# Two-layer transformer trunk with rotary attention and seven-product down projections

A Trainium2 kernel in Tile, and a series of changes to it. Each change is traced through the code, then its result is given.

The kernel runs two layers over 256 tokens of width 1024, each a gated feed-forward, an attention mixer and a second feed-forward, and then a final norm. The float32 operands of the large products are split into a high and a low part, and TensorE adds high by high, high by low and low by high in PSUM. In a down projection the 22 blocks of the inner dimension form 11 pairs. A pair named in `sums` takes a seven-product scheme, whose right-hand sums come from DRAM tiles in `kept` or are added by VectorE in `load`; the last pairs are held back and finished quarter by quarter in `close`. Buffers are tagged tiles in SBUF, PSUM and DRAM, and the framework orders their readers and writers; `Agenda` and the `beside` tables hold calls and fix the order in which the code issues them.

## The inputs

The reference program's inputs, by name, type and shape:

~~~text
x: float32 [1, 256, 1024]
ffn1_norm: float32 [2, 1024]
ffn1_w_gate: float32 [2, 1024, 2816]
ffn1_w_up: float32 [2, 1024, 2816]
ffn1_w_down: float32 [2, 2816, 1024]
mix_norm: float32 [2, 1024]
ffn2_norm: float32 [2, 1024]
ffn2_w_gate: float32 [2, 1024, 2816]
ffn2_w_up: float32 [2, 1024, 2816]
ffn2_w_down: float32 [2, 2816, 1024]
a_w_qkv: float32 [1, 1024, 3072]
a_w_o: float32 [1, 1024, 1024]
kv_norm: float32 [1024]
kv_w: float32 [1024, 2048]
b_w_q: float32 [1, 1024, 1024]
b_w_o: float32 [1, 1024, 1024]
final_norm: float32 [1024]
~~~

## The kernel

This version passes the check below. Parts that the changes do not touch are left out, as marked.

~~~python
from contextlib import ExitStack
import numpy as np
import concourse.bass as bass
import concourse.tile as tile
from concourse import mybir
from concourse.masks import make_identity
from concourse._compat import with_exitstack
F32 = mybir.dt.float32
F32R = mybir.dt.float32r
AF = mybir.ActivationFunctionType
ALU = mybir.AluOpType
P = 128
S = 256
NT = S // P
D = 1024
KD = D // P
F = 2816
KF = F // P
H = 16
DH = 64
HG = 4
NG = H // HG
ROT = 16
HALF = ROT // 2
Q = 32
LEAD = 4
EPS = 1e-6
SCALE = DH ** -0.5
BIG = 1e30
GAINS = [("ffn1_norm", 0), ("mix_norm", 0), ("ffn2_norm", 0), ("kv_norm", None),
         ("ffn1_norm", 1), ("mix_norm", 1), ("ffn2_norm", 1)]
LAST_O = ("o", H // 2 - 1)
GX = len(GAINS) * KD
HOMES = ("mk", "gf", "qk", "qk", "pT", "kx6", "kx4", "kx2", "kx0")
# ... lines 35 to 56 left out
def trunk(ctx: ExitStack, tc: tile.TileContext, a: dict, out: bass.AP):
    nc = tc.nc
    PS = bass.MemoryType.PSUM
    const = ctx.enter_context(tc.tile_pool(name="const", bufs=1))
    rawp = ctx.enter_context(tc.tile_pool(name="rawp", bufs=5))
    wp = ctx.enter_context(tc.tile_pool(name="wp", bufs=7))
    xp = ctx.enter_context(tc.tile_pool(name="xp", bufs=1))
    ap_ = ctx.enter_context(tc.tile_pool(name="ap", bufs=22))
    ep = ctx.enter_context(tc.tile_pool(name="ep", bufs=5))
    pp = ctx.enter_context(tc.tile_pool(name="pp", bufs=2))
    sp = ctx.enter_context(tc.tile_pool(name="sp", bufs=4))
    accp = ctx.enter_context(tc.tile_pool(name="accp", bufs=5, space=PS))
    trp = ctx.enter_context(tc.tile_pool(name="trp", bufs=3, space=PS))
    aside = ctx.enter_context(tc.tile_pool(name="aside", bufs=1, space=bass.MemoryType.DRAM))
    def atile(shape, dt=F32, name="a"):
        return ap_.tile(shape, dt, tag="a", name=name)
    def acc(name):
        return accp.tile([P, 512], F32, tag="acc", name=name)
    def flat(ap):
        return ap.rearrange("p c n -> p (c n)")
    def parts_of(hi, lo, src, scale=1.0, later=None):
        def rest():
            if isinstance(scale, float):
                return first, nc.vector.tensor_sub(lo, src, hi.bitcast(F32))
            return first, nc.vector.scalar_tensor_tensor(lo, src, scale, hi.bitcast(F32), op0=ALU.mult, op1=ALU.subtract)
        first = nc.scalar.activation(hi, src, AF.Copy, scale=scale)
        (later or (lambda call: call()))(rest)
    def etile(name, dt=F32):
        return ep.tile([P, S], dt, tag="e", name=name)
    def trt(name):
        return trp.tile([P, 512], F32, tag="tr", name=name)
    both = const.tile([P, GX + KD * S], F32, name="gains_hT")
    gT, hT = both[:, :GX], both[:, GX:].rearrange("p (k s) -> p k s", s=S)
    def load_x(engine, k, end):
        cols = slice(GX + k * S if k else 0, GX + end * S)
        engine.dma_start(both[:, cols], a["gains_xT"][:, cols])
    early = rawp.tile([P, 2, 2, 512], F32, tag="raw", name="raw_0")
# ... lines 94 to 101 left out
    mean = const.tile([P, 1], F32, name="mean")
    nc.vector.memset(mean, 1.0 / D)
    expo = const.tile([P, 1], F32, name="expo")
    nc.vector.memset(expo, -0.5)
    def table(func, after):
        scrap = sp.tile([P, 1], F32, tag="scrap", name="scrap")
        nc.scalar.activation(scrap, after, func, scale=0.0)
    table(AF.Silu, expo)
    ident = const.tile([P, P], F32, name="ident")
    make_identity(nc, ident)
    blocks_mean = const.tile([P, P], F32, name="blocks_mean")
    same = const.tile([P, Q], F32, name="same")
# ... lines 114 to 119 left out
    rot = const.tile([P, NT, 2, ROT], F32, name="rot")
    def load_mask(i):
        mask = xp.tile([P, 3 * P], F32, tag="mk", name=f"mask_{i}")
        nc.sync.dma_start(mask, a["masks"][i])
        return mask
    marks, loads = {}, []
    def queued(p):
        stack = ExitStack()
        for ins in marks.get(p, ()):
            stack.enter_context(tc.issue_after(ins.ins))
        return stack
    def unit(name, k, n, srcs, behind=()):
        raw = rawp.tile([P, k, n], F32, tag="raw", name=f"raw_{name}")
# ... lines 133 to 136 left out
        for j in range(0, k, 1024 // n):
            kk = min(1024 // n, k - j)
            wh = wp.tile([P, kk, n], F32R, tag="wh", name=f"wh_{name}_{j}")
            wl = wp.tile([P, kk, n], F32R, tag="wl", name=f"wl_{name}_{j}")
# ... lines 141 to 147 left out
    def rows(w, k0, k, c0, n):
        return w[k0 * P:(k0 + k) * P, c0:c0 + n].rearrange("(k p) n -> p k n", p=P)
# ... lines 150 to 167 left out
    def gain(k, gi, name, tag="x"):
        if tag == "x":
            if k % 2 == 0:
                twos[name] = xp.tile([P, 2, 2, S], F32R, tag=f"xx{k // 2}", name=f"x_{name}_{k}")
            x = twos[name][:, k % 2]
        else:
            x = xp.tile([P, 2, S], F32R, tag=f"{tag}{k}", name=f"x_{name}_{k}")
# ... lines 175 to 177 left out
    def by_token(xs):
        return [lambda k, t=t: tuple(xs[k][:, i, t * P:(t + 1) * P] for i in range(2)) for t in range(NT)]
    class Norm:
        def __init__(self, gi, name):
            self.gi, self.name, self.x, self.late, self.col, self.row = gi, name, [], [], None, None
        def block(self, k):
            self.scale(k)
            self.square(k)
        def scale(self, k):
            self.x.append(gain(k, self.gi, self.name))
        def square(self, k):
            if k % 2:
                self.two_squares(k - 1)
        def two_squares(self, k):
# ... lines 192 to 197 left out
            if k == KD - 2:
                self.ss = sp.tile([P, S], F32, tag="ss", name=f"ss_{self.name}", bufs=1)
                nc.vector.tensor_add(self.ss, self.two[:, 0], self.two[:, 1])
        def finish(self):
# ... lines 202 to 204 left out
            v = sp.tile([P, NT], F32, tag="var", name=f"v_{self.name}")
            marks[self.name] = [nc.vector.tensor_scalar_add(v, ps[:, :NT], EPS)]
            r = sp.tile([P, NT], F32, tag="rms", name=f"c_{self.name}")
            nc.gpsimd.tensor_tensor(r, v, expo.to_broadcast([P, NT]), op=ALU.pow)
            self.col = [r[:, t:t + 1] for t in range(NT)]
        def fold(self):
            turned = etile(f"t_{self.name}")
            nc.vector.transpose(turned, self.ss)
            self.part = sp.tile([P, S // Q], F32, tag="part", name=f"part_{self.name}")
            nc.vector.tensor_reduce(self.part, turned.rearrange("p (c j) -> p c j", j=Q), axis=mybir.AxisListType.X,
                                    op=ALU.add)
        def gather(self):
            ps = trt(f"row_{self.name}")[:, :S // Q]
            nc.tensor.matmul(ps, blocks_mean, self.part, start=True, stop=True)
            v = sp.tile([P, S // Q], F32, tag="vars", name=f"w_{self.name}")
            marks[self.name] = [nc.vector.tensor_scalar_add(v, ps, EPS)]
            self.root = sp.tile([P, S // Q], F32, tag="root", name=f"d_{self.name}")
            nc.gpsimd.tensor_tensor(self.root, v, expo.to_broadcast([P, S // Q]), op=ALU.pow)
        def total(self):
            def small(n):
                return sp.tile([P, S // Q], F32, tag="small", name=f"{n}_{self.name}", bufs=6)
# ... lines 226 to 234 left out
        def rooted(self):
            self.root = sp.tile([P, S // Q], F32, tag="root", name=f"d_{self.name}")
            nc.gpsimd.tensor_tensor(self.root, self.var, expo.to_broadcast([P, S // Q]), op=ALU.pow)
        def columns(self):
            r = sp.tile([P, NT], F32, tag="rms", name=f"c_{self.name}")
# ... lines 240 to 243 left out
        def no_product(self):
            self.fold()
            self.total()
            self.rooted()
            self.columns()
        def halved(self):
            half = sp.tile([P, NT], F32, tag="half", name=f"h_{self.name}")
            for t in range(NT):
                nc.gpsimd.tensor_scalar(half[:, t:t + 1], self.col[t], 0.5, None, op0=ALU.mult)
            return [half[:, t:t + 1] for t in range(NT)]
        def spread(self):
            self.row = sp.tile([P, S], F32, tag="row", name=f"r_{self.name}", bufs=1)
            nc.vector.transpose(self.row.rearrange("p (c j) -> p c j", j=Q),
                                self.root.rearrange("p (c o) -> p c o", o=1).to_broadcast([P, S // Q, Q]))
        def xs(self):
            return by_token(self.x)
    class Agenda:
        def __init__(self):
            self.now, self.calls = 0.0, []
        def after(self, wait, call, *args):
            self.calls.append((self.now + wait, call, args))
            self.calls.sort(key=lambda c: c[0])
        def soon(self, call):
            self.after(0.7, call)
        def run_next(self):
            at, call, args = self.calls.pop(0)
            self.now = max(self.now, at)
            call(*args)
# ... lines 272 to 279 left out
    class Pieces:
        def __init__(self, specs, beside):
            self.specs, self.raws, self.parts, self.rest, self.behind = specs, [], [], [], None
            self.beside = list(beside)
        def load(self, u):
            while len(self.raws) <= min(u, len(self.specs) - 1):
                name, k, n, srcs = self.specs[len(self.raws)]
                raw = rawp.tile([P, k, n], F32, tag="raw", name=f"raw_{name}")
# ... lines 288 to 292 left out
        def split(self, i):
            end = 2 * len(self.specs)
            while len(self.parts) <= min(i, end - 1):
                m = len(self.parts)
                u, j = divmod(m, 2)
                self.load(u + 2)
                name, k, n, _ = self.specs[u]
                k //= 2
                raw = self.raws[u][:, j * k:j * k + k]
                wh, wl = [wp.tile([P, k, n], F32R, tag=tag, name=f"{tag}_{name}_{j}") for tag in ("wh", "wl")]
                nc.scalar.activation(wh, raw, AF.Copy)
                self.parts.append([(wh[:, r, :], wl[:, r, :]) for r in range(k)])
                self.rest.append(lambda wl=wl, raw=raw, wh=wh: nc.vector.tensor_sub(wl, raw, wh.bitcast(F32)))
                with queued(self.behind):
                    while len(self.rest) > (m < end - 1):
                        self.rest.pop(0)()
        def __getitem__(self, i):
            return self.get(i)
        def get(self, i, lead=LEAD):
            self.split(i + lead)
            return self.parts[i]
    def joined(ac, name, s=None):
        s = etile(f"j_{name}") if s is None else s
        nc.scalar.activation(s, ac[:, S:], AF.Copy)
        nc.vector.tensor_add(s, ac[:, :S], s)
        return s
# ... lines 319 to 327 left out
    def ffn_blocks(name, wg, wu, norm, first=None, beside=(), sums=None, queue=()):
        blocks, pairs, rest = [], {}, []
        def weights(f, n):
            j = 2 * f + 2 * (n == "u")
            return unit(f"{name}_{n}{f}", KD, S, [(None, rows(wu if n == "u" else wg, 0, KD, f * P, S))], queue[j:j + 2])
        def both(f, pair):
            acs = [acc(f"{name}_{n}{f}") for n in "gu"]
            cols = slice(f % 2 * P, (f % 2 + 1) * P)
            products_t(acs, [[(wh[:, cols], wl[:, cols]) for wh, wl in w] for w in pair], norm.x, True, True)
            return acs
        def four(f, pair):
            acs = [(trt if n == "u" and (i or f % 4) else acc)(f"{name}_{n}{f + i}") for n in "gu" for i in range(2)]
            cols = [slice(i * P, (i + 1) * P) for i in range(2)]
            products_t(acs, [[(wh[:, c], wl[:, c]) for wh, wl in w] for w in pair for c in cols], norm.x, True, True)
            return acs
        def close(f, gate, up, g=None, u=None):
            g = joined(gate, f"{name}_g{f}") if g is None else g
            nc.vector.tensor_mul(g, g, norm.row)
            nc.scalar.activation(g, g, AF.Silu)
            u = joined(up, f"{name}_u{f}") if u is None else u
            pair = f // 2
            if sums is not None and pair in sums:
                if f % 2 == 0:
                    pairs[pair] = atile([P, 2, S], name=f"act2_{name}_{f}")
                prod = pairs[pair][:, f % 2]
            else:
                prod = g
            nc.vector.tensor_mul(prod, g, u)
            x = atile([P, 2, S], F32R, name=f"act_{name}_{f}")
            parts_of(x[:, 0], x[:, 1], prod)
            while rest:
                rest.pop(0)()
            if prod is not g and f % 2:
                rest.extend(quarter_sums(pairs.pop(pair), *sums[pair], f"{name}_{f}"))
            blocks.append(x)
            latest.append(x)
# ... lines 364 to 375 left out
        def early_joined(f, acs):
            return (f, *acs, *[joined(ac, f"{name}_{n}{f}", atile([P, 2, S], name=f"j_{name}_{n}{f}")[:, 0])
                               for n, ac in zip("gu", acs)])
        def opening():
            acs = [[(trt if 2 * i + j < 3 else acc)(f"{name}_{n}{i}") for j, n in enumerate("gu")] for i in range(4)]
            parts = []
            def split(raw, k, cols=slice(0, 512), by=2):
                wh, wl = parts[k]
                for i in range(0, 2, by):
                    nc.scalar.activation(wh[:, i:i + by, cols], raw[:, i:i + by, cols], AF.Copy)
                nc.vector.tensor_sub(wl[:, :, cols], raw[:, :, cols], wh[:, :, cols].bitcast(F32))
# ... lines 387 to 392 left out
            for k in range(KD):
                if k % 2 == 0:
                    raws = rawp.tile([P, 2, 2, 512], F32, tag="raw", name=f"raw_{k}") if k else early
                raw = raws[:, k % 2]
                parts.append([wp.tile([P, 2, 512], F32R, tag=tag, name=f"{tag}_0_{k}") for tag in ("wh", "wl")])
# ... lines 398 to 451 left out
    def left_sums(pairs, homes):
        sums, halves = {}, []
        assert len(pairs) <= len(homes)
        for i, home in zip(pairs, homes):
            if home in ("mk", "gf"):
                parts = xp.tile([P, 2, 512], F32R, tag=home, name=f"left_{i}")
                sums[i] = (parts[:, 0], parts[:, 1])
            elif home == "qk":
                if not halves:
                    both = ap_.tile([P, 2, 2, 512], F32R, tag=home, name=f"left_{i}", bufs=2)
                    halves += [both[:, 0], both[:, 1]]
                parts = halves.pop(0)
                sums[i] = (parts[:, 0], parts[:, 1])
            elif home == "pT":
                sums[i] = tuple(pp.tile([P, 512], F32R, tag=home, name=f"left_{i}_{j}") for j in range(2))
            else:
                sums[i] = tuple(xp.tile([P, 512], F32R, tag=f"{home[:2]}{int(home[2]) + j}", name=f"left_{i}_{j}")
                                for j in range(2))
        return sums
    latest = []
    class RightSums:
        def __init__(self, name, w, groups):
            self.kept, self.copies, self.moves = {}, [], []
            rows_of = w.rearrange("(i k p) (c n) -> k c p i n", k=2, p=P, n=512)
            for pairs in groups:
                m, step = len(pairs), max(pairs[-1] - pairs[0], 1)
                home = aside.tile([P, m, 4, 512], F32, tag=f"right_{name}{pairs[0]}", name=f"right_{name}{pairs[0]}")
# ... lines 479 to 483 left out
        def copy(self):
            if self.copies:
                with tc.issue_after(loads[-1].ins):
                    nc.sync.dma_start(*self.copies.pop(0))
        def add(self):
            if self.moves:
                to, of = self.moves.pop(0)
                nc.gpsimd.dma_start(to, of, accum_op=ALU.add)
        def paced(self):
            scrap = sp.tile([P, 1], F32, tag="scrap", name="scrap")
            mark = nc.gpsimd.tensor_copy(scrap, latest[-1][:, 0, 0:1].bitcast(F32))
            with tc.issue_after(mark.ins):
                self.add()
    class MadeSums:
        def __init__(self, name, w, pairs):
            home = aside.tile([P, len(pairs), 4, 512], F32, tag=f"made_{name}", name=f"made_{name}")
            self.w, self.name, self.todo, self.ready = w, name, list(enumerate(pairs)), []
            self.home, self.kept = home, {i: home[:, j] for j, i in enumerate(pairs)}
# ... lines 502 to 509 left out
        def make(self):
# ... lines 511 to 515 left out
            for n, part in enumerate((b11, b12, b21, b22)):
                nc.gpsimd.dma_start(self.home[:, j, n], part)
    def made(sums, loads_at, makes_at):
        calls = {}
        for at in loads_at:
            calls.setdefault(at, []).append(sums.load)
        for at in makes_at:
            calls.setdefault(at, []).insert(0, sums.make)
        return {at: lambda run=run: [call() for call in run] for at, run in calls.items()}
    def spaced(copies, adds):
        calls = {}
        for at, sums in copies:
            calls.setdefault(at, []).append(sums.copy)
        for at, sums in adds:
            calls.setdefault(at, []).append(sums.paced)
        return {at: lambda run=run: [call() for call in run] for at, run in calls.items()}
    def together(*tables):
        calls = [dict(enumerate(t)) if not isinstance(t, dict) else t for t in tables]
        def run(f):
            for t in calls:
                if f in t:
                    t[f]()
        return [lambda f=f: run(f) for f in range(KF // 2)]
    def ffn(name, layer, which, norm, after, first=None, beside=(), homes=HOMES, fast=(), queue=(), kept={}, calls={}):
        wg, wu, wd = (a[f"ffn{which}_w_{n}"][layer] for n in ("gate", "up", "down"))
        sums = left_sums(fast, homes)
        blocks = ffn_blocks(name, wg, wu, norm, first, together(beside, calls), sums, queue)
        if which == 1:
            table(AF.Exp, blocks[-1][:, 0, 0:1].bitcast(F32))
        down(f"{name}_d", wd, blocks, sums, kept, norm.halved(), after)
    def quartered(name, w, acts, sums, kept, collected, tail=2):
        blocks = [[tuple(x[:, i, t * P:(t + 1) * P] for i in range(2)) for x in acts] for t in range(NT)]
        c11, c12, m1, m5, m7 = [acc(f"dn_{name}_{n}") for n in ("11", "12", "m1", "m5", "m7")]
        c21, m6, c22 = [trt(f"dn_{name}_{n}") for n in ("21", "m6", "22")]
        begun = set()
        def add(n, ac, x, ws, last=False):
            product([ac], *x, [ws], n not in begun, last)
            begun.add(n)
        def split(n, src):
            k = src.shape[1]
            wh, wl = [wp.tile([P, k, 512], F32R, tag=tag, name=f"{tag}_{name}_{n}") for tag in ("wh", "wl")]
            nc.scalar.activation(wh, src, AF.Copy)
            nc.vector.tensor_sub(wl, src, wh.bitcast(F32))
            return [(wh[:, i, :], wl[:, i, :]) for i in range(k)]
        def load(i):
            raw = rawp.tile([P, 4, 512], F32, tag="raw", name=f"raw_{name}_{i}")
            if i in kept:
                nc.sync.dma_start(raw[:, :2], rows(w, 2 * i, 2, 0, 512))
                nc.sync.dma_start(raw[:, 2], w[(2 * i + 1) * P:(2 * i + 2) * P, 512:])
                right = rawp.tile([P, 4, 512], F32, tag="raw", name=f"raw_{name}_{i}r")
                nc.sync.dma_start(right, kept[i])
                b11, b21 = split(f"{i}a", raw[:, :2])
                b22, = split(f"{i}b", raw[:, 2:3])
                ta, tc = split(f"{i}c", right[:, :2])
                td, tb = split(f"{i}d", right[:, 2:])
                return b11, b21, b22, ta, tc, tb, td
            nc.sync.dma_start(raw.rearrange("p (k c) n -> p k (c n)", k=2), rows(w, 2 * i, 2, 0, D))
            if i not in sums:
                return split(f"{i}a", raw[:, :2]) + split(f"{i}b", raw[:, 2:])
            n = 2 * (sorted(set(sums) - set(kept)).index(i) % 2)
            ac, bd = [xp.tile([P, 2, 512], F32, tag=f"xx{n + j}", name=f"sum_{name}_{i}{('ac', 'bd')[j]}") for j in range(2)]
            nc.vector.tensor_add(ac, raw[:, 0::3], raw[:, 1:2].to_broadcast([P, 2, 512]))
            nc.vector.tensor_add(bd[:, 0], ac[:, 0], raw[:, 3])
            nc.vector.tensor_add(bd[:, 1], bd[:, 0], raw[:, 2])
            b11, b21 = split(f"{i}a", raw[:, 0::2])
            b22, = split(f"{i}b", raw[:, 3:])
            ta, tc = split(f"{i}c", ac)
            tb, td = split(f"{i}d", bd)
            return b11, b21, b22, ta, tc, tb, td
        def fast(i, ws):
            b11, b21, b22, ta, tc, tb, td = ws
            l7, l5, l6, l3 = [tuple(v[:, j * P:(j + 1) * P] for v in sums[i]) for j in range(4)]
            x = [[blocks[t][2 * i + k] for k in range(2)] for t in range(NT)]
            last = i == max(sums)
            for n, ac, left, right in (("1", m1, x[0][0], b11), ("11", c11, x[0][1], b21), ("12", c12, l3, b22),
                                       ("5", m5, l5, ta), ("7", m7, l7, tc), ("6", m6, l6, tb),
                                       ("21", c21, x[1][1], td)):
                add(n, ac, left, right, last and len(n) == 1)
        def collect():
            a, b, c, d = [atile([P, 512], name=f"co_{name}_{n}") for n in "abcd"]
# ... lines 596 to 598 left out
            nc.vector.tensor_sub(b, b, m5)
            nc.vector.scalar_tensor_tensor(d, m5, -1.0, c, op0=ALU.mult, op1=ALU.subtract)
            return [[a, b], [c, d]]
        quarters = [[("11", c11), ("12", c12)], [("21", c21), ("22", c22)]]
        pairs = KF // 2
        ahead, held = [load(0)], []
        for i in range(pairs):
# ... lines 606 to 617 left out
            else:
                held += [(2 * i + k, ws[2 * k:2 * k + 2]) for k in range(2)]
        def close(t, c, cols=slice(0, 512), ac=None, between=None):
            n = quarters[t][c][0] if ac is None else "end"
            whole = quarters[t][c][1] if ac is None else ac
            to = whole[:, :cols.stop - cols.start]
            for j, (k, ws) in enumerate(held):
                add(n, to, blocks[t][k], tuple(v[:, cols] for v in ws[c]), k == KF - 1)
                if between is not None and j == len(held) - 2:
                    between()
            return whole
        return close
    def down(name, w, acts, sums, kept, cols, norm):
        outs = []
        def collected(shared):
            for t in range(NT):
                for part in shared[t]:
                    nc.scalar.activation(part, part, AF.Copy, scale=cols[t])
            outs.extend(shared)
# ... lines 637 to 648 left out
        def turn_first():
            for half in range(2):
                turn(0, half)
        for c in range(2):
            for t in range(NT):
                ac = close(t, c, between=turn_first if (t, c) == (0, 1) else None)
                nc.vector.scalar_tensor_tensor(outs[t][c], ac, cols[t], outs[t][c], op0=ALU.mult, op1=ALU.add)
        norm.late += [lambda half=half: turn(1, half) for half in range(2)]
    def down_last(name, w, acts, sums, kept, h, cols, part, after):
        def collected(shared):
            for t in range(NT):
                for c in range(2):
                    nc.vector.scalar_tensor_tensor(h[t][c], shared[t][c], cols[t], h[t][c], op0=ALU.mult, op1=ALU.add)
        close = quartered(name, w, acts, sums, kept, collected)
        for t in range(NT):
            for c in range(2):
                n = 512 if (t, c) != (1, 1) else S
                ac = close(t, c, slice(0, n))
                nc.vector.scalar_tensor_tensor(h[t][c], ac, cols[t], h[t][c], op0=ALU.mult, op1=ALU.add)
                part(t, slice(c * 512, c * 512 + n))
            if t:
                end = close(1, 1, slice(S, 512), acc(f"dn_{name}_end")[:, :S])
                hc = h[1][1][:, S:]
                nc.vector.scalar_tensor_tensor(hc, end, cols[t], hc, op0=ALU.mult, op1=ALU.add)
                part(t, slice(512 + S, 1024), True)
            after(t)
    def out_t(name, pieces, base, blocks, norm, queue, tail=3):
        accs = [acc(f"ot_{name}_{i}") for i in range(KD // 2)]
        def step(i, k, ws):
            wh, wl = ws
            for j in range(2):
                d = slice((2 * i + j) * P, (2 * i + j + 1) * P)
                ac = accs[i][:, j * S:(j + 1) * S]
                hi, lo = blocks[k][:, 0, :], blocks[k][:, 1, :]
                nc.tensor.matmul(ac, wh[:, d], hi, start=k == 0 and j == 0, stop=False)
                nc.tensor.matmul(ac, wh[:, d], lo, start=False, stop=False)
                nc.tensor.matmul(ac, wl[:, d], hi, start=False, stop=k == KD - 1 and j == 1)
        for k in range(KD - tail):
            with queued(queue.get(k)):
                ws = pieces.get(base + k, 3)[0]
            while len(blocks) <= k:
                yield None
            for i in range(KD // 2):
                step(i, k, ws)
                yield 0.72
        held = [(k, pieces[base + k][0]) for k in range(KD - tail, KD)]
        while len(blocks) < KD:
            yield None
        for i in range(KD // 2):
# ... lines 698 to 701 left out
                nc.vector.tensor_add(hT[:, d, :], accs[i][:, j * S:(j + 1) * S], hT[:, d, :])
                norm.scale(d)
        for d in range(KD):
            norm.square(d)
    def rotate(v, t, name):
        n = v.shape[1]
        cs = rot[:, t, 0:1, :].to_broadcast([P, n, ROT])
        sn = rot[:, t, 1:2, :].to_broadcast([P, n, ROT])
        ta = sp.tile([P, n, ROT], F32, tag="rota", name=f"ra_{name}", bufs=2)
        tb = sp.tile([P, n, ROT], F32, tag="rotb", name=f"rb_{name}", bufs=2)
        nc.vector.tensor_mul(ta, v[:, :, :ROT], cs)
        nc.vector.tensor_mul(tb[:, :, :HALF], v[:, :, HALF:ROT], sn[:, :, :HALF])
        nc.vector.tensor_mul(tb[:, :, HALF:], v[:, :, :HALF], sn[:, :, HALF:])
        nc.vector.tensor_add(v[:, :, :ROT], ta, tb)
    def attention(agenda, operands, mask, name, blocks, idle):
        segs = [slice(t * P, t * P + (t + 1) * P) for t in range(NT)]
        owns = [slice(i * DH, (i + 1) * DH) for i in range(2)]
        sms, trs, pTs, scaled = {}, {}, {}, []
        def scores(pairs):
            qk, _ = operands(pairs[0] // (HG // 2))
            heads = [(p, i) for p in pairs for i in range(2)]
            ps = [(acc if n > 2 else trt)(f"s_{name}{p}_{i}") for n, (p, i) in enumerate(heads)]
            for n, (q, k) in enumerate(((0, 0), (0, 1), (1, 0))):
                for to, (p, i) in zip(ps, heads):
                    b, own = p % (HG // 2), owns[i]
                    nc.tensor.matmul(to[:, segs[1]], qk[own, q, b, 1], qk[own, k, 2 + b].rearrange("p t n -> p (t n)"),
                                     start=n == 0, stop=n == 2)
            for to, (p, i) in zip(ps, heads):
                b, own = p % (HG // 2), owns[i]
                nc.tensor.matmul(to.rearrange("p (t n) -> p t n", n=P)[:, 0::3], qk[own, 0, b, 0], qk[own, :, 2 + b, 0],
                                 start=True, stop=False)
            for to, (p, i) in zip(ps, heads):
                b, own = p % (HG // 2), owns[i]
                nc.tensor.matmul(to[:, segs[0]], qk[own, 1, b, 0], qk[own, 0, 2 + b, 0], start=False, stop=True)
            for n, (to, (p, i)) in enumerate(zip(ps, heads)):
                nm = sp.tile([P, NT], F32, tag="nm", name=f"nm_{name}{p}_{i}", bufs=8)
                ls = sp.tile([P, NT], F32, tag="ls", name=f"ls_{name}{p}_{i}", bufs=8)
                sm = sms[p, i] = atile([P, 3 * P], name=f"sm_{name}{p}_{i}")
                for t, seg in reversed(list(enumerate(segs))):
                    beside = mask[:, seg]
                    if t == 0:
                        beside = sm[:, seg]
                        nc.vector.tensor_add(beside, to[:, 3 * P:], mask[:, seg])
                    nc.vector.tensor_tensor_reduce(sm[:, seg], to[:, seg], beside, scale=-SCALE, scalar=3e38,
# ... lines 746 to 760 left out
        def turned(p, i, n):
            if n == 0:
                trs[p, i] = trt(f"pt_{name}{p}_{i}")
            nc.tensor.transpose(trs[p, i][:, n * P:(n + 1) * P], sms[p, i][:, n * P:(n + 1) * P], ident)
        def turn(p, i, begun=0):
# ... lines 766 to 768 left out
            pT = pTs[p, i] = pp.tile([P, 2, 3 * P], F32R, tag="pT", name=f"pT_{name}{p}_{i}")
            hi = nc.scalar.activation(pT[:, 0], tr, AF.Copy)
            def rest():
                marks[p] = [hi, nc.vector.tensor_sub(pT[:, 1], tr, pT[:, 0].bitcast(F32))]
            agenda.soon(rest)
        def values(p, follow=False):
            g, b = divmod(p, HG // 2)
            po = (trt if p in (5, 7) else acc)(f"po_{name}{p}")
# ... lines 777 to 796 left out
            for own, ac in zip(owns, acs):
                nc.scalar.activation(s[own], ac[DH:], AF.Copy)
            agenda.soon(lambda: close(p, s, acs))
        def values_on(p):
            values(p, True)
        def close(p, s, acs):
            for own, ac in zip(owns, acs):
                nc.vector.tensor_add(s[own], ac[:DH], s[own])
            x = atile([P, 2, S], F32R, name=f"oT_{name}{p}")
            def split():
                parts_of(x[:, 0], x[:, 1], s, later=lambda low: agenda.soon(lambda: marks.update({("o", p): low()})))
            agenda.soon(split)
            agenda.after(1.5, arrived, x)
        def arrived(x):
            blocks.append(x)
            if len(blocks) == KD:
                table(AF.Silu, x[:, 0, 0:1].bitcast(F32))
        return scores, turn, values, values_on
    def mixer(name, segs, plan, wo, mask, after, queue={}, beside=(), idle={}):
        n = HG * DH
        blocks, heads, qks, vss = [], {}, {}, {}
        specs = []
        for i, (norm, x, parts) in enumerate(segs):
            ends = [0]
            for part in parts:
                ends.append(ends[-1] + part[3])
            for k0 in range(0, KD, 4):
                specs.append((f"{''.join(part[0] for part in parts)}{name}{i}_{k0}", 4, ends[-1],
                              [(slice(at, at + c), rows(w, k0, 4, c0, c)) for at, (_, w, c0, c, _) in zip(ends, parts)]))
        base = 2 * len(specs)
        specs += [(f"{name}o_{u}", 2, D, [(None, rows(wo, 2 * u, 2, 0, D))]) for u in range(KD // 2)]
        pieces = Pieces(specs, beside)
        agenda = Agenda()
        def column(norm):
            if norm is segs[0][0]:
                norm.finish()
            else:
                norm.no_product()
            pieces.behind = norm.name
        for norm in {id(norm): norm for norm, _, _ in segs}.values():
            for i in range(len(norm.late)):
                agenda.after(1.5 + 0.5 * i, lambda norm=norm: norm.late.pop(0)())
            if norm.col is None:
                agenda.after(8.7 if norm is segs[0][0] else 14.0, column, norm)
        scores, turn, values, values_on = attention(agenda, lambda g: (qks[g], vss.get(g)), mask, name, blocks, idle)
        def turns(p):
            for i in range(2):
                turn(p, i)
        def turn_in(g, t):
            if t == 0:
                qks[g] = ap_.tile([P, 2, 4, NT, P], F32R, tag="qk", name=f"qk_{name}{g}", bufs=2)
            tr = trt(f"qt_{name}{g}_{t}")
            for i, kind in enumerate("qk"):
                s = heads[kind, g, t].rearrange("p a b -> p (a b)")
                for k in range(2):
                    at = (2 * i + k) * P
                    nc.tensor.transpose(tr[:, at:at + P], s[:, k * P:(k + 1) * P], ident)
            parts_of(*[qks[g][:, i, :, t, :] for i in range(2)], tr.rearrange("p (k n) -> p k n", n=P), later=agenda.soon)
            if t == NT - 1:
                for wait, step, p in plan[g]:
                    agenda.after(wait, {"s": scores, "t": turns, "v": values, "vt": values_on}[step], p)
        def evacuate(i, t, r, ac, parts):
            at, turned = 0, []
            wide = sum(c for kind, _, _, c, _ in parts if kind != "v")
            if wide:
                rt = atile([P, wide // DH, DH], name=f"rt_{name}{i}_{t}")
                nc.scalar.activation(flat(rt), ac[:, :wide], AF.Copy, scale=r)
                agenda.soon(lambda: rotate(rt, t, f"{name}{i}_{t}"))
            for kind, _, _, c, first in parts:
                for j in range(c // n):
# ... lines 867 to 893 left out
    def first(k):
        if k % 2 == 0:
            load_x(nc.sync, k, k + 2 if k else 1)
        n0.scale(k)
    n0, n1, n2 = Norm(0, "n0"), Norm(1, "n1"), Norm(2, "n2")
    n3, n5, n6 = Norm(4, "n3"), Norm(5, "n5"), Norm(6, "n6")
    f10, f20, f11, f21 = [RightSums(name, w, groups) for name, w, groups in (
        ("f10_d", a["ffn1_w_down"][0], ((1, 3), (5, 7))),
        ("f20_d", a["ffn2_w_down"][0], ((2, 4), (6, 8))),
        ("f11_d", a["ffn1_w_down"][1], ((1, 3), (5, 7))),
        ("f21_d", a["ffn2_w_down"][1], ((1, 2), (4, 5), (7, 8))))]
    calls_f10 = spaced([(at, f10) for at in (2, 2, 3, 3, 4, 4, 5, 5)], [(at, f10) for at in (3, 4, 5, 6, 7, 8, 9, 9)])
    ffn("f10", 0, 1, n0, n1, first, fast=(1, 2, 3, 4, 5, 6, 7), kept=f10.kept, calls=calls_f10)
    nc.sync.dma_start(rot, a["rot"].rearrange("t p c n -> p t c n"))
    mask = load_mask(0)
    xs = n1.xs()
    w, n = a["a_w_qkv"][0], HG * DH
    qk = [(n1, xs, [("q", w, g * n, n, g), ("k", w, H * DH + g * n, n, g)]) for g in range(NG)]
    v = [(n1, xs, [("v", w, 2 * H * DH + g * n, 2 * n, g)]) for g in (0, 2)]
    def steps(g, first, *at):
        return [(first, "s", (2 * g, 2 * g + 1))] + [(wait, step, 2 * g + i)
                                                     for wait, step, i in zip(at, "tvtv", (0, 0, 1, 1))]
    def joined_steps(g, first, *at):
        return [(first, "s", (2 * g, 2 * g + 1))] + [(wait, step, 2 * g + i)
                                                     for wait, step, i in zip(at, ("t", "vt", "v"), (0, 0, 1))]
    def ending(at, apart=2.6):
        return [(at, "t", 4)] + [(at + apart * i + 2.1, "vt" if i < 3 else "v", 4 + i) for i in range(4)]
    mixer("a", [qk[0], v[0], qk[1], qk[2], qk[3], v[1]],
          [steps(0, 3.0, 11.0, 14.5, 16.5, 19.3), steps(1, 3.0, 11.0, 13.8, 16.5, 19.3), steps(2, 3.0),
           [(4.0, "s", (6, 7))] + ending(8.4)],
          a["a_w_o"][0], mask, n2, {3: 4, 4: 5}, beside=[lambda: None] * 2 + [f20.copy] * 12, idle={4: [f20.add] * 2, 8: [f20.add], 12: [f20.add], 16: [f20.add] * 3})
    calls_f20 = spaced([(at, f11) for at in range(4, 8)], [(1, f20)] + [(at, f11) for at in range(6, 10)])
    m20 = MadeSums("f20_d", a["ffn2_w_down"][0], (0, 3, 7))
    ffn("f20", 0, 2, n2, n3, fast=tuple(range(9)), queue=(6, 7) + (LAST_O,) * 6, kept=m20.kept | f20.kept,
        calls=calls_f20, beside=together(made(m20, (0, 1, 2), (1, 2, 3))))
    kx = []
    calls_f11 = spaced([(at, f11) for at in range(1, 5)], [(at, f11) for at in range(2, 10, 2)])
    ffn("f11", 1, 1, n3, n5, homes=HOMES[:5]+("qk","qk"), fast=(1, 2, 3, 4, 5, 6, 7),
        beside=[lambda k=k: kx.append(gain(k, 3, "kx", "kx")) for k in range(KD)], kept=f11.kept, calls=calls_f11)
    mask = load_mask(1)
    xkv, xq = by_token(kx), n5.xs()
    wq, wkv = a["b_w_q"][0], a["kv_w"]
    kv = [(n3, xkv, [("k", wkv, g * n, n, g), ("v", wkv, H * DH + g * n, n, g)]) for g in range(2)]
    q = [(n5, xq, [("q", wq, g * n, 2 * n, g)]) for g in (0, 2)]
    k2, v2 = [(n3, xkv, [(kind, wkv, c0 + 2 * n, 2 * n, 2)]) for kind, c0 in (("k", 0), ("v", H * DH))]
    mixer("b", [kv[0], q[0], kv[1], k2, q[1], v2],
          [joined_steps(0, 3.0, 11.0, 15.5, 19.8), joined_steps(1, 4.0, 12.4, 16.5, 20.7), [],
           steps(2, 2.2) + [(7.0, "s", (6, 7))] + ending(9.4, 2.7)],
          a["b_w_o"][0], mask, n6, {3: 4}, beside=[lambda: None] * 2 + [f21.copy] * 12, idle={4: [f21.add], 8: [f21.add] * 2, 16: [f21.add] * 3})
    gfin = xp.tile([P, D], F32, tag="gf", name="gfin")
    nc.sync.dma_start(gfin, a["final_norm"].rearrange("(o d) -> o d", o=1).to_broadcast([P, D]))
    calls_f21 = spaced([], [(at, f21) for at in range(1, 7)])
    sums = left_sums((1, 2, 3, 4, 5, 6, 7, 8), ("mk", "kx4", "kx6", "qk", "qk", "pT","qk","qk"))
    h = [[xp.tile([P, 512], F32, tag=f"kx{2 * t + c}", name=f"h_{t}_{c}") for c in range(2)] for t in range(NT)]
    def turn_h(t, c):
        tr = trt(f"h_{t}_{c}")
        for k in range(4):
            nc.tensor.transpose(tr[:, k * P:(k + 1) * P], hT[:, 4 * c + k, t * P:(t + 1) * P], ident)
        nc.scalar.activation(h[t][c], tr, AF.Copy)
    turns = [lambda t=t, c=c: turn_h(t, c) for t in range(NT) for c in range(2)]
    blocks = ffn_blocks("f21", a["ffn2_w_gate"][1], a["ffn2_w_up"][1], n6, beside=together([lambda: None] + turns, calls_f21), sums=sums,
                        queue=(4, 5, 6, 7) + (LAST_O,) * 4)
    parts = [[], []]
    outs = [[None, None] for t in range(NT)]
    def finish_part(t, cols, last=False):
        n = cols.stop - cols.start
        part = sp.tile([P, 1], F32, tag="ssqf", name=f"ssq_{t}_{cols.start}", bufs=5)
        junk = atile([P, 512], name=f"sq_{t}_{cols.start}")[:, :n]
        c, o = divmod(cols.start, 512)
        src = h[t][c][:, o:o + n]
        if last:
            nc.vector.tensor_tensor_reduce(junk, src, src, scale=1.0 / D, scalar=total(t), op0=ALU.mult, op1=ALU.add,
                                           accum_out=part)
            parts[t] = [part]
# ... lines 968 to 970 left out
        if o == 0:
            outs[t][c] = atile([P, 512], name=f"out_{t}_{c}")
        nc.vector.tensor_mul(outs[t][c][:, o:o + n], src, gfin[:, cols])
    def total(t):
        v = sp.tile([P, 1], F32, tag="varf", name=f"var_{t}")
        nc.gpsimd.tensor_scalar(v, parts[t][0], parts[t][1], EPS, op0=ALU.add, op1=ALU.add)
        for part in parts[t][2:]:
            nc.gpsimd.tensor_tensor(v, v, part, op=ALU.add)
        return v
    def finish(t):
        v = total(t) if len(parts[t]) > 1 else parts[t][0]
        r = sp.tile([P, 1], F32, tag="rmsf", name=f"rms_{t}")
        nc.gpsimd.tensor_tensor(r, v, expo, op=ALU.pow)
        if t == 0:
            for c in range(2):
                nc.scalar.activation(outs[t][c], outs[t][c], AF.Copy, scale=r)
                nc.sync.dma_start(out[0, :P, c * 512:(c + 1) * 512], outs[t][c])
            return
        first, own, rest, left = outs[t][1][:, :S], outs[t][0][:, :384], outs[t][1][:, S:], outs[t][0][:, 384:]
        nc.scalar.activation(own, own, AF.Copy, scale=r)
        for part in (first, left, rest):
            nc.vector.tensor_scalar_mul(part, part, r)
        for engine, part, c0 in ((nc.sync, first, 512), (nc.scalar, outs[t][0], 0), (nc.sync, rest, 512 + S)):
            engine.dma_start(out[0, t * P:(t + 1) * P, c0:c0 + part.shape[-1]], part)
    down_last("f21_d", a["ffn2_w_down"][1], blocks, sums, f21.kept, h, n6.halved(), finish_part, finish)
_INS = ["ffn1_w_gate", "ffn1_w_up", "ffn1_w_down", "ffn2_w_gate", "ffn2_w_up", "ffn2_w_down",
        "a_w_qkv", "a_w_o", "kv_w", "b_w_q", "b_w_o", "final_norm"]
def kernel(**inputs):
    import concourse.bacc as bacc
    from concourse.bass_utils import run_bass_kernel_spmd
    nc = bacc.Bacc("TRN2", target_bir_lowering=False, num_devices=1, dynamic_dma_scratch_size=1024)
    rot, masks = shape_constants()
    x = np.asarray(inputs["x"])[0]
    xT = x.T.reshape(KD, P, S).transpose(1, 0, 2)
    rows = [np.asarray(inputs[n] if layer is None else inputs[n][layer]) for n, layer in GAINS]
    gains = np.concatenate([g.reshape(KD, P) for g in rows]).T
    gains_xT = np.concatenate([gains, xT.reshape(P, KD * S)], axis=1)
    arrays, args = {}, {}
    for name, v in [(n, inputs[n]) for n in _INS] + [("gains_xT", gains_xT), ("rot", rot), ("masks", masks)]:
        v = np.ascontiguousarray(v)
        arrays[f"in_{name}_dram"] = v
        args[name] = nc.dram_tensor(f"in_{name}_dram", v.shape, mybir.dt.from_np(v.dtype), kind="ExternalInput").ap()
    out = nc.dram_tensor("out_0_dram", (1, S, D), F32, kind="ExternalOutput").ap()
    with tile.TileContext(nc) as tc:
        trunk(tc, args, out)
    r = run_bass_kernel_spmd(nc, [arrays], core_ids=[0])
    return r.results[0]["out_0_dram"]
~~~

## The check

Each version is built for the chip and then run in the instruction-level simulator with its race detector on. The run must end, and the outputs must be finite and agree with the reference within bounds. A version can fail by a data race (a PSUM bank conflict among them), a semaphore race, a deadlock, NaN or inf, wrong values, a read of memory that it has not written, or a refusal by the build. The simulator fills memory that was never written with NaN and refuses most reads of bytes that still belong to an earlier tile. Tile gives a tile its slot at its first write; tiles of one tag take their slots in the order in which the code first writes them, while other ready work may be reordered; a deadlock over slots is found when the kernel is built.

## Change 1, to the kernel above

~~~diff
--- before.py
+++ after.py
@@ -664,7 +664,7 @@
             for c in range(2):
                 n = 512 if (t, c) != (1, 1) else S
                 ac = close(t, c, slice(0, n))
-                nc.vector.scalar_tensor_tensor(h[t][c], ac, cols[t], h[t][c], op0=ALU.mult, op1=ALU.add)
+                nc.vector.scalar_tensor_tensor(h[t][c][:, :n], ac[:, :n], cols[t], h[t][c][:, :n], op0=ALU.mult, op1=ALU.add)
                 part(t, slice(c * 512, c * 512 + n))
             if t:
                 end = close(1, 1, slice(S, 512), acc(f"dn_{name}_end")[:, :S])
~~~

In `down_last`, the update of `h[t][c]` from the accumulator returned by `close` is narrowed from the whole tile to its first `n` columns. Two things are to be checked: whether every partial sum that `c22` holds in columns `S:` still reaches `h[1][1]`, and whether each column that `part` reads has had all its contributions added by then.

For `(t, c) == (1, 1)`, `n` is 256. `close` adds the held pairs into `c22[:, :256]` and returns all of `c22`; their columns 256 to 511 go into the separate `dn_{name}_end` accumulator. `sums` covers pairs 1 to 8, and `fast` never names `c22`. `tail=2` holds pairs 9 and 10, so pair 0 is the plain pair that is not held. The kernel above reads all 512 columns of `c22` here, and a read of unwritten bytes fails the check, so pair 0 has filled columns `S:`. The full-width update was their only route into `h[1][1]`. With `ac[:, :n]` nothing reads them any more.

`part(1, slice(512, 768))` follows `collected` and the narrowed update, so those columns are complete. `part(t, slice(512 + S, 1024), True)` follows the update from `end`, which holds only the held pairs.

Rows 128 to 255 of the output, columns 768 to 1023, therefore lack pair 0's share: 256 of 2816 inner terms. Their sums of squares are taken from the same incomplete values.

Verdict: it gives wrong values.

Result: the version gave wrong values.

~~~text
output 0 (1, 256, 1024): relative error 5.091e-02 (under 2e-2 is asked for); farthest at (0, 245, 773): 2.2107555866241455 for 4.223181247711182
~~~

## Change 2, to the kernel above

~~~diff
--- before.py
+++ after.py
@@ -572,7 +572,7 @@
             nc.sync.dma_start(raw.rearrange("p (k c) n -> p k (c n)", k=2), rows(w, 2 * i, 2, 0, D))
             if i not in sums:
                 return split(f"{i}a", raw[:, :2]) + split(f"{i}b", raw[:, 2:])
-            n = 2 * (sorted(set(sums) - set(kept)).index(i) % 2)
+            n = 2 * (sorted(set(sums) - set(kept)).index(i) % 2 if name != "f21_d" else 0)
             ac, bd = [xp.tile([P, 2, 512], F32, tag=f"xx{n + j}", name=f"sum_{name}_{i}{('ac', 'bd')[j]}") for j in range(2)]
             nc.vector.tensor_add(ac, raw[:, 0::3], raw[:, 1:2].to_broadcast([P, 2, 512]))
             nc.vector.tensor_add(bd[:, 0], ac[:, 0], raw[:, 3])
@@ -923,9 +923,7 @@
            [(4.0, "s", (6, 7))] + ending(8.4)],
           a["a_w_o"][0], mask, n2, {3: 4, 4: 5}, beside=[lambda: None] * 2 + [f20.copy] * 12, idle={4: [f20.add] * 2, 8: [f20.add], 12: [f20.add], 16: [f20.add] * 3})
     calls_f20 = spaced([(at, f11) for at in range(4, 8)], [(1, f20)] + [(at, f11) for at in range(6, 10)])
-    m20 = MadeSums("f20_d", a["ffn2_w_down"][0], (0, 3, 7))
-    ffn("f20", 0, 2, n2, n3, fast=tuple(range(9)), queue=(6, 7) + (LAST_O,) * 6, kept=m20.kept | f20.kept,
-        calls=calls_f20, beside=together(made(m20, (0, 1, 2), (1, 2, 3))))
+    ffn("f20", 0, 2, n2, n3, fast=(1, 2, 3, 4, 5, 6, 7, 8), queue=(6, 7) + (LAST_O,) * 6, kept=f20.kept, calls=calls_f20)
     kx = []
     calls_f11 = spaced([(at, f11) for at in range(1, 5)], [(at, f11) for at in range(2, 10, 2)])
     ffn("f11", 1, 1, n3, n5, homes=HOMES[:5]+("qk","qk"), fast=(1, 2, 3, 4, 5, 6, 7),
@@ -940,10 +938,9 @@
           [joined_steps(0, 3.0, 11.0, 15.5, 19.8), joined_steps(1, 4.0, 12.4, 16.5, 20.7), [],
            steps(2, 2.2) + [(7.0, "s", (6, 7))] + ending(9.4, 2.7)],
           a["b_w_o"][0], mask, n6, {3: 4}, beside=[lambda: None] * 2 + [f21.copy] * 12, idle={4: [f21.add], 8: [f21.add] * 2, 16: [f21.add] * 3})
-    gfin = xp.tile([P, D], F32, tag="gf", name="gfin")
-    nc.sync.dma_start(gfin, a["final_norm"].rearrange("(o d) -> o d", o=1).to_broadcast([P, D]))
+    m21 = MadeSums("f21_d", a["ffn2_w_down"][1], (0, 3))
     calls_f21 = spaced([], [(at, f21) for at in range(1, 7)])
-    sums = left_sums((1, 2, 3, 4, 5, 6, 7, 8), ("mk", "kx4", "kx6", "qk", "qk", "pT","qk","qk"))
+    sums = left_sums(range(9), ("mk", "kx4", "kx6", "qk", "qk", "pT", "qk", "qk", "gf"))
     h = [[xp.tile([P, 512], F32, tag=f"kx{2 * t + c}", name=f"h_{t}_{c}") for c in range(2)] for t in range(NT)]
     def turn_h(t, c):
         tr = trt(f"h_{t}_{c}")
@@ -951,7 +948,7 @@
             nc.tensor.transpose(tr[:, k * P:(k + 1) * P], hT[:, 4 * c + k, t * P:(t + 1) * P], ident)
         nc.scalar.activation(h[t][c], tr, AF.Copy)
     turns = [lambda t=t, c=c: turn_h(t, c) for t in range(NT) for c in range(2)]
-    blocks = ffn_blocks("f21", a["ffn2_w_gate"][1], a["ffn2_w_up"][1], n6, beside=together([lambda: None] + turns, calls_f21), sums=sums,
+    blocks = ffn_blocks("f21", a["ffn2_w_gate"][1], a["ffn2_w_up"][1], n6, beside=together([lambda: None] + turns, calls_f21, made(m21, (0, 1), (1, 2))), sums=sums,
                         queue=(4, 5, 6, 7) + (LAST_O,) * 4)
     parts = [[], []]
     outs = [[None, None] for t in range(NT)]
@@ -992,7 +989,9 @@
             nc.vector.tensor_scalar_mul(part, part, r)
         for engine, part, c0 in ((nc.sync, first, 512), (nc.scalar, outs[t][0], 0), (nc.sync, rest, 512 + S)):
             engine.dma_start(out[0, t * P:(t + 1) * P, c0:c0 + part.shape[-1]], part)
-    down_last("f21_d", a["ffn2_w_down"][1], blocks, sums, f21.kept, h, n6.halved(), finish_part, finish)
+    gfin = xp.tile([P, D], F32, tag="xx2", name="gfin")
+    nc.sync.dma_start(gfin, a["final_norm"].rearrange("(o d) -> o d", o=1).to_broadcast([P, D]))
+    down_last("f21_d", a["ffn2_w_down"][1], blocks, sums, m21.kept | f21.kept, h, n6.halved(), finish_part, finish)
 _INS = ["ffn1_w_gate", "ffn1_w_up", "ffn1_w_down", "ffn2_w_gate", "ffn2_w_up", "ffn2_w_down",
         "a_w_qkv", "a_w_o", "kv_w", "b_w_q", "b_w_o", "final_norm"]
 def kernel(**inputs):
~~~

The change drops `m20` from `f20`, gives `f21` nine fast pairs with `m21` making two, pins the `f21_d` sums to `xx0` and `xx1`, and loads `gfin` later into `xx2`. Two things are to be checked: whether `gfin` can take `xx2` without a slot deadlock, and whether every column of `ac` that `down_last` reads has been written when pair 0 is fast.

`gfin` is 4 KiB per partition, the size of an `xx2` tile, and `xx2` has one slot. Its holder is the `n6` tile for `k` 4 and 5, read by the gate and up products of `f21`, all issued before the `gfin` load. `f21.kept` and `m21.kept` cover pairs 0 to 5, 7 and 8, so only pair 6 makes sums in `load`, with `n` 0, in `xx0` and `xx1`. The products need nothing from `gfin`, so no circle forms.

Pairs 0 to 8 are now all in `sums`. `fast` adds to `m1`, `c11`, `c12`, `m5`, `m7`, `m6` and `c21`, never to `c22`. Pairs 9 and 10 are held, and `close(1, 1, slice(0, 256))` writes them to `c22[:, :256]` only. Columns 256 to 511 go to the `end` accumulator. `close` still returns all of `c22`, and `scalar_tensor_tensor(h[t][c], ac, ...)` reads 512 columns.

`c22` is a `trt` tile. Its unwritten half still belongs to an up-projection tile from `four`, so the read is refused. On the chip those stale sums would be added to `h[1][1]`.

Verdict: it reads memory that it has not written, or goes out of bounds.

Result: the version read memory that it had not written, or went out of bounds.

~~~text
RuntimeError: Attempt to read data for psum tensor dn_f21_d_22_10051 (id: 355) accessed memory that's potentially conflicting with
  - f21_u19_9806 (line 87, id: 343)
~~~

## Change 3, to the kernel above

~~~diff
--- before.py
+++ after.py
@@ -705,14 +705,11 @@
             norm.square(d)
     def rotate(v, t, name):
         n = v.shape[1]
-        cs = rot[:, t, 0:1, :].to_broadcast([P, n, ROT])
-        sn = rot[:, t, 1:2, :].to_broadcast([P, n, ROT])
-        ta = sp.tile([P, n, ROT], F32, tag="rota", name=f"ra_{name}", bufs=2)
-        tb = sp.tile([P, n, ROT], F32, tag="rotb", name=f"rb_{name}", bufs=2)
-        nc.vector.tensor_mul(ta, v[:, :, :ROT], cs)
-        nc.vector.tensor_mul(tb[:, :, :HALF], v[:, :, HALF:ROT], sn[:, :, :HALF])
-        nc.vector.tensor_mul(tb[:, :, HALF:], v[:, :, :HALF], sn[:, :, HALF:])
-        nc.vector.tensor_add(v[:, :, :ROT], ta, tb)
+        both_of = sp.tile([P, n, 2, ROT], F32, tag="rot2", name=f"ra_{name}", bufs=2)
+        nc.vector.tensor_mul(both_of, v[:, :, :ROT].unsqueeze(2).to_broadcast([P, n, 2, ROT]),
+                             rot[:, t].unsqueeze(1).to_broadcast([P, n, 2, ROT]))
+        a_, b_ = [both_of[:, :, i].rearrange("p n (k h) -> p n k h", k=2) for i in range(2)]
+        nc.vector.tensor_add(v[:, :, :ROT].rearrange("p n (k h) -> p n k h", k=2), a_, b_[:, :, ::-1])
     def attention(agenda, operands, mask, name, blocks, idle):
         segs = [slice(t * P, t * P + (t + 1) * P) for t in range(NT)]
         owns = [slice(i * DH, (i + 1) * DH) for i in range(2)]
@@ -812,9 +809,10 @@
             if len(blocks) == KD:
                 table(AF.Silu, x[:, 0, 0:1].bitcast(F32))
         return scores, turn, values, values_on
-    def mixer(name, segs, plan, wo, mask, after, queue={}, beside=(), idle={}):
+    def mixer(name, segs, plan, wo, mask, after, queue={}, beside=(), idle={}, far={}):
         n = HG * DH
         blocks, heads, qks, vss = [], {}, {}, {}
+        turning, fetched = {}, {}
         specs = []
         for i, (norm, x, parts) in enumerate(segs):
             ends = [0]
@@ -837,7 +835,7 @@
             for i in range(len(norm.late)):
                 agenda.after(1.5 + 0.5 * i, lambda norm=norm: norm.late.pop(0)())
             if norm.col is None:
-                agenda.after(8.7 if norm is segs[0][0] else 14.0, column, norm)
+                agenda.after(8.7 if norm is segs[0][0] else 11.5, column, norm)
         scores, turn, values, values_on = attention(agenda, lambda g: (qks[g], vss.get(g)), mask, name, blocks, idle)
         def turns(p):
             for i in range(2):
~~~

`rotate` now forms the cosine and sine products in one multiply and adds the sine half with its halves swapped, and a mixer's second norm runs `column` at 11.5 instead of 14.0. Two things are to be checked: whether each swapped element of `b_` carries the sine factor its destination needs, and whether `n5.col` is computed after its inputs and before its use.

The first multiply forms `both_of[:, :, 1]` as `v[j] * sn[j]`, with both factors at the same index `j`. `b_[:, :, ::-1]` then swaps the halves, so destination 0 to 7 receives `v[8 + j] * sn[8 + j]`. The replaced lines gave it `v[:, :, HALF:ROT]` times `sn[:, :, :HALF]`, that is `v[8 + j] * sn[j]`. Destination 8 to 15 likewise now gets `sn[:HALF]` in place of `sn[HALF:]`.

A rotation subtracts the sine term in one half and adds it in the other. The old code only adds, in `tensor_add(v[:, :, :ROT], ta, tb)`, so the two halves of `sn` carry opposite signs. The swap moves each sign to the wrong half, and every head of q and k is turned by the negative angle. The score of two tokens depends on the difference of their angles, so its sine part changes sign in both mixers, and the output is wrong.

The second place holds. `n5.late` runs at 1.5 and 2.0, before `column` at 11.5, and the q evacuations that read `n5.col` were already behind 14.0.

Verdict: it gives wrong values.

Result: the version gave wrong values.

~~~text
output 0 (1, 256, 1024): relative error 9.877e-01 (under 2e-2 is asked for); farthest at (0, 226, 154): -6.900258541107178 for 5.869234561920166
~~~

## Change 4, to the kernel above

~~~diff
--- before.py
+++ after.py
@@ -664,7 +664,7 @@
             for c in range(2):
                 n = 512 if (t, c) != (1, 1) else S
                 ac = close(t, c, slice(0, n))
-                nc.vector.scalar_tensor_tensor(h[t][c], ac, cols[t], h[t][c], op0=ALU.mult, op1=ALU.add)
+                nc.vector.scalar_tensor_tensor(h[t][c][:, :n], ac[:, :n], cols[t], h[t][c][:, :n], op0=ALU.mult, op1=ALU.add)
                 part(t, slice(c * 512, c * 512 + n))
             if t:
                 end = close(1, 1, slice(S, 512), acc(f"dn_{name}_end")[:, :S])
@@ -923,9 +923,7 @@
            [(4.0, "s", (6, 7))] + ending(8.4)],
           a["a_w_o"][0], mask, n2, {3: 4, 4: 5}, beside=[lambda: None] * 2 + [f20.copy] * 12, idle={4: [f20.add] * 2, 8: [f20.add], 12: [f20.add], 16: [f20.add] * 3})
     calls_f20 = spaced([(at, f11) for at in range(4, 8)], [(1, f20)] + [(at, f11) for at in range(6, 10)])
-    m20 = MadeSums("f20_d", a["ffn2_w_down"][0], (0, 3, 7))
-    ffn("f20", 0, 2, n2, n3, fast=tuple(range(9)), queue=(6, 7) + (LAST_O,) * 6, kept=m20.kept | f20.kept,
-        calls=calls_f20, beside=together(made(m20, (0, 1, 2), (1, 2, 3))))
+    ffn("f20", 0, 2, n2, n3, fast=(1, 2, 3, 4, 5, 6, 7, 8), queue=(6, 7) + (LAST_O,) * 6, kept=f20.kept, calls=calls_f20)
     kx = []
     calls_f11 = spaced([(at, f11) for at in range(1, 5)], [(at, f11) for at in range(2, 10, 2)])
     ffn("f11", 1, 1, n3, n5, homes=HOMES[:5]+("qk","qk"), fast=(1, 2, 3, 4, 5, 6, 7),
@@ -940,10 +938,9 @@
           [joined_steps(0, 3.0, 11.0, 15.5, 19.8), joined_steps(1, 4.0, 12.4, 16.5, 20.7), [],
            steps(2, 2.2) + [(7.0, "s", (6, 7))] + ending(9.4, 2.7)],
           a["b_w_o"][0], mask, n6, {3: 4}, beside=[lambda: None] * 2 + [f21.copy] * 12, idle={4: [f21.add], 8: [f21.add] * 2, 16: [f21.add] * 3})
-    gfin = xp.tile([P, D], F32, tag="gf", name="gfin")
-    nc.sync.dma_start(gfin, a["final_norm"].rearrange("(o d) -> o d", o=1).to_broadcast([P, D]))
+    m21 = MadeSums("f21_d", a["ffn2_w_down"][1], (0, 3))
     calls_f21 = spaced([], [(at, f21) for at in range(1, 7)])
-    sums = left_sums((1, 2, 3, 4, 5, 6, 7, 8), ("mk", "kx4", "kx6", "qk", "qk", "pT","qk","qk"))
+    sums = left_sums(range(9), ("mk", "kx4", "kx6", "qk", "qk", "pT", "qk", "qk", "gf"))
     h = [[xp.tile([P, 512], F32, tag=f"kx{2 * t + c}", name=f"h_{t}_{c}") for c in range(2)] for t in range(NT)]
     def turn_h(t, c):
         tr = trt(f"h_{t}_{c}")
@@ -951,7 +948,7 @@
             nc.tensor.transpose(tr[:, k * P:(k + 1) * P], hT[:, 4 * c + k, t * P:(t + 1) * P], ident)
         nc.scalar.activation(h[t][c], tr, AF.Copy)
     turns = [lambda t=t, c=c: turn_h(t, c) for t in range(NT) for c in range(2)]
-    blocks = ffn_blocks("f21", a["ffn2_w_gate"][1], a["ffn2_w_up"][1], n6, beside=together([lambda: None] + turns, calls_f21), sums=sums,
+    blocks = ffn_blocks("f21", a["ffn2_w_gate"][1], a["ffn2_w_up"][1], n6, beside=together([lambda: None] + turns, calls_f21, made(m21, (0, 1), (1, 2))), sums=sums,
                         queue=(4, 5, 6, 7) + (LAST_O,) * 4)
     parts = [[], []]
     outs = [[None, None] for t in range(NT)]
@@ -992,7 +989,9 @@
             nc.vector.tensor_scalar_mul(part, part, r)
         for engine, part, c0 in ((nc.sync, first, 512), (nc.scalar, outs[t][0], 0), (nc.sync, rest, 512 + S)):
             engine.dma_start(out[0, t * P:(t + 1) * P, c0:c0 + part.shape[-1]], part)
-    down_last("f21_d", a["ffn2_w_down"][1], blocks, sums, f21.kept, h, n6.halved(), finish_part, finish)
+    gfin = xp.tile([P, D], F32, tag="xx2", name="gfin")
+    nc.sync.dma_start(gfin, a["final_norm"].rearrange("(o d) -> o d", o=1).to_broadcast([P, D]))
+    down_last("f21_d", a["ffn2_w_down"][1], blocks, sums, m21.kept | f21.kept, h, n6.halved(), finish_part, finish)
 _INS = ["ffn1_w_gate", "ffn1_w_up", "ffn1_w_down", "ffn2_w_gate", "ffn2_w_up", "ffn2_w_down",
         "a_w_qkv", "a_w_o", "kv_w", "b_w_q", "b_w_o", "final_norm"]
 def kernel(**inputs):
~~~

The change drops `m20`, gives `f21` nine fast pairs with `m21` making two, loads `gfin` later into `xx2`, and narrows the `h[t][c]` update in `down_last` to `n` columns. Two things are to be checked: whether `c22` holds nothing in columns `S:` that `h[1][1]` needs, and whether `gfin` can take `xx2` once `n6.x` is done, with no sums tile conflicting.

`left_sums(range(9), ...)` puts pairs 0 to 8 in `sums`, and `fast` adds to seven accumulators, none of them `c22`. Pairs 9 and 10 are held. `close(1, 1, slice(0, 256))` writes them to `c22[:, :256]`, and the second `close` puts their columns 256 to 511 into `end`, which is added to `h[1][1][:, S:]`. The fast pairs reach all 512 columns through `collected`. So `c22[:, S:]` holds nothing, and `ac[:, :n]` reads exactly what was written.

The groups of `f21` name pairs 1, 2, 4, 5, 7 and 8, and `m21` has 0 and 3. Two loads at 0 and 1 and two makes at 1 and 2 fill the latter before `load(0)`. Only pair 6 makes sums in `load`: its index is 0, so `n` is 0 and it takes `xx0` and `xx1`. `xx2` passes from the `n6` tile to `gfin` alone. The gate and up products that release it precede the `gfin` load and do not depend on it. Pair 8's left sums use `gf`, which `gfin` no longer takes. In `f20` pair 0 is now plain, and pairs 1, 3, 5 and 7 make their sums in `xx0` to `xx3`; the sums are read by the adds and splits inside each pair's own `load`, so a later pair waits for earlier work alone.

Verdict: it passes the check.

Result: the version passed the check.

## Change 5, on top of change 4

~~~diff
--- before.py
+++ after.py
@@ -664,7 +664,7 @@
             for c in range(2):
                 n = 512 if (t, c) != (1, 1) else S
                 ac = close(t, c, slice(0, n))
-                nc.vector.scalar_tensor_tensor(h[t][c][:, :n], ac[:, :n], cols[t], h[t][c][:, :n], op0=ALU.mult, op1=ALU.add)
+                nc.vector.scalar_tensor_tensor(h[t][c], ac, cols[t], h[t][c], op0=ALU.mult, op1=ALU.add)
                 part(t, slice(c * 512, c * 512 + n))
             if t:
                 end = close(1, 1, slice(S, 512), acc(f"dn_{name}_end")[:, :S])
@@ -948,7 +948,7 @@
             nc.tensor.transpose(tr[:, k * P:(k + 1) * P], hT[:, 4 * c + k, t * P:(t + 1) * P], ident)
         nc.scalar.activation(h[t][c], tr, AF.Copy)
     turns = [lambda t=t, c=c: turn_h(t, c) for t in range(NT) for c in range(2)]
-    blocks = ffn_blocks("f21", a["ffn2_w_gate"][1], a["ffn2_w_up"][1], n6, beside=together([lambda: None] + turns, calls_f21, made(m21, (0, 1), (1, 2))), sums=sums,
+    blocks = ffn_blocks("f21", a["ffn2_w_gate"][1], a["ffn2_w_up"][1], n6, beside=together([lambda: None] + turns, calls_f21), sums=sums,
                         queue=(4, 5, 6, 7) + (LAST_O,) * 4)
     parts = [[], []]
     outs = [[None, None] for t in range(NT)]
~~~

The `h[t][c]` update in `down_last` again covers the whole tile, and `made(m21, ...)` leaves the `beside` table of `f21`. Two things are to be checked: whether every column of `c22` that the full-width update reads has been written by a matmul, and whether the `m21.kept` entries passed to `down_last` are filled in DRAM before `load` reads them.

As in the version it starts from, `sums` covers pairs 0 to 8 and `fast` never names `c22`. Pairs 9 and 10 reach it through `close(1, 1, slice(0, 256))`, which writes `c22[:, :256]`. The full-width `scalar_tensor_tensor` reads columns 256 to 511 as well, which no matmul of this tile wrote. That is a fault, but it stands after the whole pair loop.

The `m21` tile `made_f21_d` in DRAM has one writer: `nc.gpsimd.dma_start(self.home[:, j, n], part)` in `make`. `make` is called only through the table that `made` builds, and with `made(m21, (0, 1), (1, 2))` gone it is called zero times. `m21.kept` still lists pairs 0 and 3, and `down_last` still receives `m21.kept | f21.kept`.

`quartered` starts with `ahead, held = [load(0)], []`. Pair 0 is in `kept`, so with `i` 0 `nc.sync.dma_start(right, kept[i])` fetches four 512-column blocks that were never written. The simulator fills these with NaN, so this load breaks before any product that uses its data, ahead of the `c22` read. A chip would take whatever the DRAM held as weights.

Verdict: it produces NaN or inf.

Result: the version produced NaN or inf.

~~~text
NonfiniteError: made_f21_d_8628 has 262144 nan elements, 100%
~~~

## Change 6, to the kernel above

~~~diff
--- before.py
+++ after.py
@@ -572,7 +572,7 @@
             nc.sync.dma_start(raw.rearrange("p (k c) n -> p k (c n)", k=2), rows(w, 2 * i, 2, 0, D))
             if i not in sums:
                 return split(f"{i}a", raw[:, :2]) + split(f"{i}b", raw[:, 2:])
-            n = 2 * (sorted(set(sums) - set(kept)).index(i) % 2)
+            n = 2 * (sorted(set(sums) - set(kept)).index(i) % 2 if name != "f21_d" else 0)
             ac, bd = [xp.tile([P, 2, 512], F32, tag=f"xx{n + j}", name=f"sum_{name}_{i}{('ac', 'bd')[j]}") for j in range(2)]
             nc.vector.tensor_add(ac, raw[:, 0::3], raw[:, 1:2].to_broadcast([P, 2, 512]))
             nc.vector.tensor_add(bd[:, 0], ac[:, 0], raw[:, 3])
@@ -923,9 +923,7 @@
            [(4.0, "s", (6, 7))] + ending(8.4)],
           a["a_w_o"][0], mask, n2, {3: 4, 4: 5}, beside=[lambda: None] * 2 + [f20.copy] * 12, idle={4: [f20.add] * 2, 8: [f20.add], 12: [f20.add], 16: [f20.add] * 3})
     calls_f20 = spaced([(at, f11) for at in range(4, 8)], [(1, f20)] + [(at, f11) for at in range(6, 10)])
-    m20 = MadeSums("f20_d", a["ffn2_w_down"][0], (0, 3, 7))
-    ffn("f20", 0, 2, n2, n3, fast=tuple(range(9)), queue=(6, 7) + (LAST_O,) * 6, kept=m20.kept | f20.kept,
-        calls=calls_f20, beside=together(made(m20, (0, 1, 2), (1, 2, 3))))
+    ffn("f20", 0, 2, n2, n3, fast=(1, 2, 3, 4, 5, 6, 7, 8), queue=(6, 7) + (LAST_O,) * 6, kept=f20.kept, calls=calls_f20)
     kx = []
     calls_f11 = spaced([(at, f11) for at in range(1, 5)], [(at, f11) for at in range(2, 10, 2)])
     ffn("f11", 1, 1, n3, n5, homes=HOMES[:5]+("qk","qk"), fast=(1, 2, 3, 4, 5, 6, 7),
~~~

The change removes `m20`, so `f20` runs fast pairs 1 to 8 with only `f20.kept`, and places all `f21_d` sums in `xx0` and `xx1`. Two things are to be checked: whether pairs 0, 3 and 7 of `f20` get complete products without `m20`, and whether pairs 3 and 6 of `f21_d` can take the same two slots in turn without a deadlock.

`f20` now has `fast` 1 to 8, and the groups of `f20.kept` name 2, 4, 6 and 8, so `kept[i]` is never asked for 0, 3 or 7. Pair 0 is outside `sums`: `load` fetches its 256 rows at all 1024 columns and returns four plain weight blocks. Pairs 1, 3, 5 and 7 form `ac` and `bd` on VectorE from `raw` alone. The name is `f20_d`, so `n` is 0, 2, 0, 2. Pairs 5 and 7 reuse the slots of 1 and 3, and the argument below for `f21_d` holds for them too. `left_sums` needs eight of the nine `HOMES`.

In `f21_d` the groups keep 1, 2, 4, 5, 7 and 8, leaving 3 and 6, and `n` is 0 for both. `xx0` and `xx1` have one slot each. The readers of pair 3's `ac` and `bd` are the adds and the two splits, all issued inside `load(3)`, before `load(6)`. The matmuls take these sums only through the `wh` and `wl` tiles. Those splits wait for `wp` slots that products of earlier pairs release, and these need nothing from pair 6. Every wait runs from pair 6 back to earlier work, so no circle closes. `gfin` stays in `gf`, and `xx2` and `xx3` take no sums here.

Verdict: it passes the check.

Result: the version passed the check.
